# A change to a kernel

A Trainium2 kernel in raw Bass. Each change is traced through the code before it is run; then its result is given, and at the end why.

## The inputs

From the reference program:

~~~python
D_MODEL = 1024
BATCH = 1
SEQ = 512
DEPTH = 2
N_A_LAYERS = DEPTH // 2
N_B_LAYERS = DEPTH - N_A_LAYERS
PLE_DIM = 256
D_FF = 4 * D_MODEL
NORM_EPS = 1e-6
RWKV_HEAD = 64
RWKV_HEADS = D_MODEL // RWKV_HEAD
DECAY_LORA = max(32, int(round(D_MODEL ** 0.5 * 1.8 / 32)) * 32)
AAA_LORA = max(32, int(round(D_MODEL ** 0.5 * 1.8 / 32)) * 32)
GATE_LORA = max(32, int(round(0.6 * D_MODEL ** 0.8 / 32)) * 32)
GN_EPS = 64e-5
DIFF_HEAD = 64
DIFF_HEADS = D_MODEL // (2 * DIFF_HEAD)
DIFF_QK = DIFF_HEADS * 2 * DIFF_HEAD
DIFF_V = DIFF_HEADS * 2 * DIFF_HEAD
Q_BLOCK = 128
N_BUCKETS = 32
MAX_DIST = 128
kernel_name = "yoco_rwkv7_diffattn_hybrid"
_drawn_inputs = setup_inputs
def setup_inputs(seed: int = 0) -> dict:
    key = jax.random.key(seed)
    ks = iter(jax.random.split(key, 40))
    nrm = lambda shape, s: jax.random.normal(next(ks), shape, jnp.float32) * s
    uni = lambda shape, lo, hi: jax.random.uniform(next(ks), shape, jnp.float32, lo, hi)
    D, NA, NB = D_MODEL, N_A_LAYERS, N_B_LAYERS
    return {
        "x": nrm((BATCH, SEQ, D), 1.0),
        "p": nrm((DEPTH, BATCH, SEQ, PLE_DIM), 1.0),
        "norm_g": 1.0 + nrm((DEPTH, 3, D), 0.05),
        "mlp_w1": nrm((DEPTH, D, D_FF), D ** -0.5),
        "mlp_w2": nrm((DEPTH, D_FF, D), D_FF ** -0.5),
        "ple_w_up": nrm((DEPTH, PLE_DIM, D), PLE_DIM ** -0.5),
        "ple_w_gate": nrm((DEPTH, D, D), D ** -0.5),
        "rwkv_mix": uni((NA, 6, D), 0.0, 1.0),
        "rwkv_w_rkvo": nrm((NA, 4, D, D), D ** -0.5),
        "rwkv_w0": uni((NA, D), -4.0, 1.0),
        "rwkv_w1": nrm((NA, D, DECAY_LORA), D ** -0.5),
        "rwkv_w2": nrm((NA, DECAY_LORA, D), 0.5 * DECAY_LORA ** -0.5),
        "rwkv_a0": nrm((NA, D), 0.1),
        "rwkv_a1": nrm((NA, D, AAA_LORA), D ** -0.5),
        "rwkv_a2": nrm((NA, AAA_LORA, D), AAA_LORA ** -0.5),
        "rwkv_g1": nrm((NA, D, GATE_LORA), D ** -0.5),
        "rwkv_g2": nrm((NA, GATE_LORA, D), GATE_LORA ** -0.5),
        "rwkv_k_k": 0.85 + nrm((NA, D), 0.05),
        "rwkv_k_a": 1.0 + nrm((NA, D), 0.05),
        "rwkv_r_k": nrm((NA, RWKV_HEADS, RWKV_HEAD), 0.1),
        "rwkv_ln_w": 1.0 + nrm((NA, D), 0.05),
        "rwkv_ln_b": nrm((NA, D), 0.02),
        "kv_norm_g": 1.0 + nrm((D,), 0.05),
        "w_k_shared": nrm((D, DIFF_QK), D ** -0.5),
        "w_v_shared": nrm((D, DIFF_V), D ** -0.5),
        "k_norm_g": 1.0 + nrm((DIFF_HEAD,), 0.05),
        "diff_w_q": nrm((NB, D, DIFF_QK), D ** -0.5),
        "diff_q_norm_g": 1.0 + nrm((NB, DIFF_HEAD), 0.05),
        "diff_lam": nrm((NB, 4, DIFF_HEAD), 0.1),
        "diff_subln_g": 1.0 + nrm((NB, 2 * DIFF_HEAD), 0.05),
        "diff_w_o": nrm((NB, DIFF_V, D), DIFF_V ** -0.5),
        "rel_bias": nrm((N_BUCKETS, DIFF_HEADS), 0.5),
    }
def setup_inputs(seed=0):
    import zlib
    import numpy as np
    out = dict(_drawn_inputs(seed))
    spreads = {}
    factors = {'rwkv_w1': 2.931,
     'rwkv_w2': 2.918,
     'rwkv_a0': 2.71,
     'rwkv_k_k': 4.864,
     'rwkv_ln_b': 4.792,
     'kv_norm_g': 2.918,
     'k_norm_g': 5.953,
     'diff_q_norm_g': 5.622,
     'diff_lam': 7.351,
     'diff_subln_g': 3.316}
    for name, (base, spread) in spreads.items():
        noise = np.random.default_rng([zlib.crc32(name.encode()), seed]).standard_normal(out[name].shape)
        drawn = base * np.exp(spread * noise) if base else spread * noise
        out[name] = __import__('jax').numpy.asarray(drawn.astype(out[name].dtype))
    for name, factor in factors.items():
        out[name] = (out[name] * factor).astype(out[name].dtype)
    return out
~~~

## The kernel

This version passes the check below. Parts that the changes do not touch are left out, as marked.

~~~python
import math
from contextlib import ExitStack
import numpy as np
import concourse.bass as bass
from concourse import mybir
F32 = mybir.dt.float32
F32R = mybir.dt.float32r
ALU = mybir.AluOpType
ACT = mybir.ActivationFunctionType
AX = mybir.AxisListType
P = 128
D = 1024
S = 512
CT = D // P
TT = S // P
FF = 4 * D
PLE = 256
HD = 64
CH = 64
QUAD = 4
# ... lines 21 to 23 left out
LAMBDA_INIT = 0.8 - 0.6 * math.exp(-0.3)
KAPPA = math.exp(-0.5)
NEG = -1.0e30
NORM_EPS, GN_EPS = 1e-6, 64e-5
(V_N00, V_N01, V_N02, V_N10, V_N11, V_N12, V_KV, V_MIX, _1, _2, _3, _4, _5,
 V_W0, V_A0, V_KK, V_KA, V_LNW, V_LNB, V_RK) = range(20)
NV = 20
MIX_R, MIX_W, MIX_K, MIX_V, MIX_A, MIX_G = range(6)
# ... lines 32 to 38 stand in the diff
C_CEN = C_IDS + CH
C_SEL = C_CEN + P
C_EXP = C_SEL + 32
C_HOT = C_EXP + D
C_ALL = C_HOT + 640
def shape_constants():
# ... lines 45 to 49 left out
    for lv in range(LEVELS):
# ... lines 51 to 53 left out
        c[:, C_LVL + lv * P:C_LVL + (lv + 1) * P] = low
        c[:, C_LVS + lv * CH:C_LVS + (lv + 1) * CH] = low[:, :CH] + low[:, CH:]
    s, t = (i % CH)[:, None], np.arange(CH)[None, :]
    c[:, C_IDS:C_IDS + CH] = s == t
# ... lines 58 to 63 stand in the diff
        c[h, C_EXP + h * HD:C_EXP + (h + 1) * HD] = 1
# ... lines 65 to 74 left out
class Link:
    def __init__(self, eng, sem):
        self.eng, self.sem, self.n = eng, sem, 0
    def mark(self, ins):
        ins.then_inc(self.sem, 1)
        self.n = self.n + 1
    def wait(self):
        self.eng.wait_ge(self.sem, self.n)
# ... lines 83 to 85 left out
N_W1, N_A1, N_G1, N_WA2, N_K, N_R, N_V, N_G2, N_WO = 0, 1, 2, 3, 4, 8, 12, 16, 17
L_MLP = (21, 74)
N_KS, N_VS, N_Q, N_DO = 58, 62, 66, 70
N_ALL = 111
X_W, X_A, X_G, X_K, X_R, X_V, X_Y, X_M0, X_P0, X_KV, X_Q, X_O, X_M1, X_P1 = (8 * i for i in range(14))
def trunk(nc, x, p, norm_g, mlp_w1, mlp_w2, ple_w_up, ple_w_gate, rwkv_mix, rwkv_w_rkvo, rwkv_w0, rwkv_w1,
# ... lines 92 to 96 left out
    with ctx:
# ... lines 98 to 100 left out
        def at(name, offset, shape, dtype=F32):
            size = int(np.prod(shape[1:])) * 4
            assert offset + size <= slab_bytes, (name, offset, size)
            return nc.alloc_sbuf_tensor_at(name, shape, dtype, offset=base + offset)
        W_RAW, W_HI, W_LO, XH, XL, XX = 0, 16384, 32768, 49152, 65536, 81920
        ST, HIDH, HIDL, RSTD, TMP, CST = 98432, 180352, 186496, 192640, 194688, 202880
# ... lines 107 to 111 left out
        X = at("X", XX, [P, CT, S + 4])
        lora_h = at("lora_h", HIDH, [P, 3, S], F32R)
        lora_l = at("lora_l", HIDL, [P, 3, S], F32R)
        rstd = at("rstd", RSTD, [P, S])
        tmp = at("tmp", TMP, [P, 4, S])
# ... lines 117 to 122 stand in the diff
        eps_n, eps_g, eps_0 = small[:, 84:85], small[:, 85:86], small[:, 86:87]
# ... lines 124 to 137 stand in the diff
        gn_c = at("gn_c", ST + 3 * 16384, [P, C_HOT - C_CEN])
        centre, head_sel, head_exp = gn_c[:, 0:P], gn_c[:, P:P + 32], gn_c[0:D // HD, P + 32:]
        prep_a = at("prep_a", HIDH, [P, S])
        prep_b = at("prep_b", HIDL, [P, S])
# ... lines 142 to 162 left out
        VT = at("VT", ST + 32768, [P, CT, TT, P])
# ... lines 164 to 168 left out
        hot = at("hot", ST + 65536, [P, 640])
        relb = at("relb", ST + 69632, [P, 8])
        bvec = at("bvec", ST + 73728, [8, 640])
        lrow = at("lrow", HIDH + 4096, [P, 4, HD])
# ... lines 173 to 185 stand in the diff
            hid_f hid_hi hid_rdy sq_rdy p_tr p_hi p_rdy sig upd far_row bv_mm bv_ev
            qk_sq qk_ps qk_rt qk_n v_tr v_ev s_mm lg pexp rec scaled at_rdy at_tr at_ev o_mm o_cp o_sq o_ps o_rt o_rs ob_ps o_f
# ... lines 188 to 193 stand in the diff
            return PV[:, c, v:v + 1]
        def block_rows(w, m2):
            return w.rearrange("(k p) n -> p k n", p=P)[:, :, bass.ds(m2 * 256, 256)]
        block = ctx.enter_context(nc.Block())
# ... lines 198 to 204 stand in the diff
            def load(n, par, parts):
                for dst, src in parts:
                    sp.dma_start(dst, src).then_inc(raw[par], 16)
# ... lines 208 to 288 left out
        def _(pool):
            def low(n, par, rng, first):
                pool.wait_ge(s.w_hi, n + 1)
                if not first:
                    pool.wait_ge(s.pe_step, 8 * (n - 1))
# ... lines 294 to 299 stand in the diff
            def lows(n0, n1):
# ... lines 301 to 305 left out
            link = Link(pool, s.pool_link)
# ... lines 307 to 353 left out
        def _(pe):
            mm = pe.matmul
# ... lines 356 to 364 left out
            pe.wait_ge(s.cst_in, 16)
            pe.wait_ge(s.rows_in, 160)
            for c in range(CT):
# ... lines 368 to 387 stand in the diff
                    if x_base is not None:
                        pe.wait_ge(s.x_ready, x_base + k + 1)
                    if hook and k in hook:
                        hook[k]()
                    for m in range(width):
# ... lines 393 to 401 stand in the diff
            dense_block(2, 0, 0, 2, X_G)
            pe.wait_ge(s.w_lo, 4)
            pe.wait_ge(s.lora_rdy, 1)
            for g in range(8):
# ... lines 406 to 413 left out
                for m in range(2):
                    c = (2 * g + m) % 8
                    w = (whi[r, 1, c * P:(c + 1) * P], wlo[r, 1, c * P:(c + 1) * P])
                    ins = three(pb[2 * pair + m][:, :], 3, w, (lora_h[r, 0, :], lora_l[r, 0, :]), True, True)
                ins.then_inc(s.pe_step, 1)
# ... lines 419 to 428 stand in the diff
                elif t < 6:
                    pe.wait_ge(s.dense_a, 20 + 2 * (t - 1))
                elif t < 10:
                    pe.wait_ge(s.dense_v, 2 * (t - 5))
# ... lines 433 to 439 stand in the diff
            pe.wait_ge(s.bd_zero, 6)
            pe.wait_ge(s.set_zero, 8)
            pe.wait_ge(s.inv_in, 16)
            def score(q, i):
# ... lines 444 to 450 left out
                for u in range(QUAD):
                    t = slice(tokens.start + u * CH, tokens.start + (u + 1) * CH)
                    ins = mm(pb[3 + 2 * (q % 2) + i][:, u * P:(u + 1) * P], src[:, u, :], St[:, LW:R_ + 1, q // 2, t],
                             start=True, stop=True)
                ins.then_inc(s.sc_mm, 1)
            def turn(q, i):
# ... lines 457 to 460 left out
                for u in range(QUAD):
                    ins = pe.transpose(pb[2][:, u * P:(u + 1) * P], (Bbd, Kbd, Vbd)[i][:, u, :], ident)
                ins.then_inc(s.tr_mm, 1)
            def level_p(q, lv):
# ... lines 465 to 472 left out
                for u in range(QUAD):
                    T = (id_st, Pst[par][:, u, :])[lv] if lv < 2 else Tst[par][:, u, :]
# ... lines 475 to 493 left out
            def chain_z(o, j):
                oB, oK, oV, oLak, oLrb, oLrk, oTiT, oA = sets[o % 3]
                J = 4 * o + j
# ... lines 497 to 512 left out
            def chain_h(o, j):
                oB, oK, oV, oLak, oLrb, oLrk, oTiT, oA = sets[o % 3]
                J = 4 * o + j
# ... lines 516 to 633 left out
            def proj(n0, x_base, ev0, hook=None):
                for b in range(4):
                    if b >= 2:
                        pe.wait_ge(s.dense_v, ev0 + 2 * (b - 1))
                    dense_block(n0 + b, (n0 + b) % 2, b % 2, 2, x_base if b == 0 else None, hook if b == 0 else None)
# ... lines 639 to 676 left out
            def ple(layer, n, x_base, ev_a, ev0):
                pe.wait_ge(s.w_lo, n + 1)
                pe.wait_ge(s.p_rdy, 2 * (layer + 1))
                pe.wait_ge(s.dense_v, ev0)
                for m in range(CT):
                    if m >= 4:
                        pe.wait_ge(s.dense_a, ev_a + m - 3)
                    for k in range(2):
                        ins = three(pb[m % 4][:, :], n, wslice(n % 2, k * 1024 + m * P), (lora_h[:, k, :], lora_l[:, k, :]),
                                    k == 0, k == 1)
                    ins.then_inc(s.pe_step, 1)
                norm_total(4)
                for b in range(4):
                    if b < 2:
                        pe.wait_ge(s.dense_a, ev_a + 6 + 2 * b)
                    else:
                        pe.wait_ge(s.dense_v, ev0 + 2 * (b - 1))
                    dense_block(n + 1 + b, (n + 1 + b) % 2, b % 2, 2, x_base if b == 0 else None)
# ... lines 695 to 703 left out
                def f():
                    for i in (i0, i0 + 1):
                        pe.wait_ge(s.qk_sq, i + 1)
                        if i == 0:
                            pe.wait_ge(s.bv_ev, 2)
                        if i >= 2:
                            pe.wait_ge(s.qk_rt, i - 1)
                        mm(pb[4 + i % 2][:, :], bones, tmp[:, i % 2, :], start=True, stop=True).then_inc(s.qk_ps, 1)
                return f
            def v_turn(i0):
                def f():
                    for i in (i0, i0 + 1):
                        pe.wait_ge(s.dense_v, 80 + i + 1)
                        if i >= 2:
                            pe.wait_ge(s.v_ev, i - 1)
                        for t in range(TT):
                            ins = pe.transpose(pb[6 + i % 2][:, t * P:(t + 1) * P], tmp[:, 2 + i % 2, t * P:(t + 1) * P], ident)
                        ins.then_inc(s.v_tr, 1)
# ... lines 722 to 787 left out
            for c in range(CT):
# ... lines 789 to 791 left out
                for t in range(TT):
                    ins = pe.transpose(pb[4 + c % 4][:, t * P:(t + 1) * P], X[:, c, t * P:(t + 1) * P], ident)
                ins.then_inc(s.fin_tr, 1)
        @block.scalar
# ... lines 796 to 802 stand in the diff
                             (vrows[7:13, :], rwkv_mix[0]), (vrows[13:14, :], rwkv_w0), (vrows[14:15, :], rwkv_a0),
                             (vrows[15:16, :], rwkv_k_k), (vrows[16:17, :], rwkv_k_a), (vrows[17:18, :], rwkv_ln_w),
                             (vrows[18:19, :], rwkv_ln_b), (vrows[19:20, :], rwkv_r_k.rearrange("o h n -> o (h n)"))):
                act.dma_start(dst, src).then_inc(s.rows_in, 16)
            for i, src in ((0, row(k_norm_g)), (1, diff_q_norm_g)):
                for h in range(2):
                    act.dma_start(hrows[i:i + 1, h * HD:(h + 1) * HD], src).then_inc(s.hrows_in, 16)
# ... lines 810 to 815 stand in the diff
                    act.wait_ge(s.pe_step, 8 * (n - 1))
                A(whi[:, par, rng], wraw[:, par, rng], ACT.Copy).then_inc(s.w_hi, 1)
            def split_high(k, src, gain, free):
                if free is not None:
                    act.wait_ge(s.pe_step, free + k + 1)
                if gain is None:
                    A(xh[:, k, :], src, ACT.Copy).then_inc(s.x_hi, 1)
                else:
                    A(xh[:, k, :], src, ACT.Copy, scale=gain).then_inc(s.x_hi, 1)
# ... lines 825 to 868 stand in the diff
                A(rstd[:, :], pb[m][:, :], ACT.Sigmoid).then_inc(s.dense_a, 1)
                act.wait_ge(s.dense_a, 3 + m)
                A(lora_h[:, 1 + m, :], rstd[:, :], ACT.Copy).then_inc(s.lora_hi, 1)
            for g in range(8):
                act.wait_ge(s.pe_step, 24 + g + 1)
                for m in range(2):
                    c = (2 * g + m) % 8
                    kind, bias = (LW, V_W0) if g < 4 else (A_, V_A0)
# ... lines 877 to 909 stand in the diff
            act.wait_ge(s.set_zero, 8)
            act.wait_ge(s.dense_v, 8)
# ... lines 912 to 938 left out
            def decayed(o, j):
                J = 4 * o + j
# ... lines 941 to 947 left out
            def take_u(o, j):
                J = 4 * o + j
# ... lines 950 to 1018 left out
            def square(c, slot, src_sem, src_count):
# ... lines 1020 to 1026 stand in the diff
                    if n0 == N_WO or b:
                        high(n0 + b + 1, (n0 + b + 1) % 2)
                    for m in range(2):
                        square(2 * b + m, m, s.dense_v, ev0 + 2 * b + m + 1)
# ... lines 1031 to 1059 left out
            def ple(layer, n, gain, free, ni):
                splits(gain, free)
                high(n + 1, (n + 1) % 2)
                for m in range(CT):
                    act.wait_ge(s.pe_step, 8 * n + m + 1)
                    A(UP[:, m, :], pb[m % 4][:, :], ACT.Copy).then_inc(s.dense_a, 1)
                norm_root(ni)
                for b in range(4):
                    if n + 2 + b < N_ALL:
                        high(n + 2 + b, (n + b) % 2)
                    for m in range(2):
                        c = 2 * b + m
                        act.wait_ge(s.dense_v, 64 + 88 * layer + c + 1)
                        A(tmp[:, m, :], tmp[:, m, :], ACT.Sigmoid).then_inc(s.sig, 1)
                    if layer == 0:
                        for m in range(2):
# ... lines 1076 to 1089 stand in the diff
                if i >= 2:
                    act.wait_ge(s.qk_n, i - 1)
                A(tmp[:, i % 2, :], dst[:, i % 8, :], ACT.Square).then_inc(s.qk_sq, 1)
# ... lines 1093 to 1126 left out
            def exps(i):
# ... lines 1128 to 1131 left out
                for m in range(2):
                    k = 2 * (i % 2) + m
                    A(Pr[i % 2][:, m, 0:w], Lg[i % 2][:, m, 0:w], ACT.Exp, bias=st_n[:, k:k + 1], scale=-1.0,
                      accum_out=st_l[:, k:k + 1]).then_inc(s.pexp, 1)
# ... lines 1136 to 1158 left out
            A(rstd[0:8, :], pb[7][0:8, :], ACT.Sqrt, bias=eps_n[0:8, :], scale=1.0 / P).then_inc(s.o_rt, 1)
            act.wait_ge(s.pe_step, 8 * N_DO)
            for h in range(8):
                act.wait_ge(s.o_f, h + 1)
# ... lines 1163 to 1171 stand in the diff
                    .then_inc(s.fin_ev, 1)
        @block.vector
        def _(dve):
            link = Link(dve, s.vec_link)
            tt, stt, ts = dve.tensor_tensor, dve.scalar_tensor_tensor, dve.tensor_scalar
            dve.memset(eps_n, NORM_EPS).then_inc(s.vec_link, 1)
            dve.memset(eps_g, GN_EPS).then_inc(s.vec_link, 1)
# ... lines 1179 to 1228 stand in the diff
                        mixed(k + 1)
                    dve.wait_ge(s.mix_b, 8 * i + k + 1)
                    low(k, tmp[:, 2 + k % 2, :], 8 * i + k)
# ... lines 1232 to 1284 stand in the diff
            for t in (MnT[0], MnT[1], *(sets[k][i] for k in range(3) for i in (3, 6))):
                dve.memset(t[:, :, :], 0.0).then_inc(s.set_zero, 1)
            dve.wait_ge(s.set_zero, 8)
            dve.wait_ge(s.inv_in, 16)
# ... lines 1289 to 1319 left out
            def state(o, j):
                J = 4 * o + j
# ... lines 1322 to 1380 left out
            for c in range(CT):
# ... lines 1382 to 1391 left out
                tt(tmp[:, 2 + c % 2, :], t, pb[6 + c % 2][:, :], ALU.mult).then_inc(s.y_fin, 1)
                if c:
                    low(c - 1, tmp[:, 2 + (c - 1) % 2, :], X_Y + c - 1)
            dve.wait_ge(s.y_fin, CT)
# ... lines 1396 to 1418 stand in the diff
                for k in range(CT):
                    dve.wait_ge(s.x_hi, base + k + 1)
                    stt(xl[:, k, :], X[:, k, 0:S], vec(k, gain), xh[:, k, :].bitcast(F32), ALU.mult, ALU.subtract)\
                        .then_inc(s.x_ready, 1)
            def mlp(layer, n0, ev0):
                for half in range(2):
# ... lines 1425 to 1444 left out
                    if half == 1:
                        for k in range(2):
# ... lines 1447 to 1453 stand in the diff
                            residual(2 * g + m, pb[2 * (g % 2) + m][:, :])
# ... lines 1455 to 1457 left out
            def ple(layer, n, gain, base, ni):
# ... lines 1459 to 1465 stand in the diff
                        tt(tmp[:, m, :], pb[2 * (b % 2) + m][:, :], rstd[:, :], ALU.mult).then_inc(s.dense_v, 1)
                    for m in range(2):
                        c = 2 * b + m
                        dve.wait_ge(s.sig, 8 * layer + c + 1)
                        dve.wait_ge(s.dense_a, 36 + 8 * layer + c + 1)
                        link(tt(tmp[:, m, :], tmp[:, m, :], UP[:, c, :], ALU.mult))
                        residual(c, tmp[:, m, :], s.upd)
                        if layer == 0:
# ... lines 1474 to 1486 stand in the diff
            dve.tensor_copy(bvec[:, S:640], pb[6][0:8, 0:128]).then_inc(s.bv_ev, 1)
# ... lines 1488 to 1520 left out
            def logits(i):
# ... lines 1522 to 1526 left out
                for m in range(2):
                    k = 2 * (i % 2) + m
                    dve.wait_ge(s.s_mm, 2 * i + m + 1)
                    dve.tensor_tensor_reduce(out=Lg[i % 2][:, m, 0:w], in0=pb[2 * (i % 2) + m][:, 0:w], in1=bias,
                                             scale=-1.0, scalar=3.0e38, op0=ALU.add, op1=ALU.min,
                                             accum_out=st_n[:, k:k + 1]).then_inc(s.lg, 1)
# ... lines 1533 to 1553 left out
            for h in range(8):
# ... lines 1555 to 1557 left out
                if h >= 2:
                    dve.wait_ge(s.x_ready, X_O + h - 1)
                stt(tmp[:, 2 + h % 2, :], QT[:, h, :], subg, pb[4 + h % 4][:, :], ALU.mult, ALU.mult).then_inc(s.o_f, 1)
                if h:
# ... lines 1562 to 1572 stand in the diff
        "diff_q_norm_g", "diff_lam", "diff_subln_g", "diff_w_o", "rel_bias"]
def build(nc, shapes):
    args = [nc.dram_tensor(f"in_{n}_dram", shape, F32, kind="ExternalInput").ap() for n, shape in shapes]
# ... lines 1576 to 1587 left out
~~~

## The check

Each version is built for the chip and then run in the instruction-level simulator with its race detector on. The run must end, and the outputs must be finite and agree with the reference within bounds. A version can fail by a data race, a semaphore race, a deadlock, NaN or inf, wrong values, a read of memory that it has not written, or a refusal by the build. The simulator fills memory that was never written with NaN and refuses most reads of bytes that still belong to an earlier tile.

## Change 1, to the kernel above

~~~diff
--- before.py
+++ after.py
@@ -32,7 +32,8 @@
 C_ID, C_BONES, C_ONES = 0, 128, 256
 C_LVL = 384
 C_TRS = C_LVL + LEVELS * P
-C_SEG = C_TRS + 2 * CH
+C_EX2 = C_TRS + 2 * CH
+C_SEG = C_EX2 + P
 C_END = C_SEG + S
 C_LVS = C_END
 C_IDS = C_LVS + LEVELS * CH
@@ -58,6 +59,8 @@
     c[:, C_TRS:C_TRS + CH] = s < t
     c[:, C_TRS + CH:C_TRS + 2 * CH] = s <= t
     c[:, C_SEG:C_SEG + S] = (np.arange(S) % CH != 0)[None, :]
+    c[::32, C_EX2:C_EX2 + HD] = 1
+    c[16::32, C_EX2 + HD:C_EX2 + P] = 1
     c[:, C_CEN:C_CEN + P] = np.eye(P) - ((i[:, None] // HD) == (i[None, :] // HD)) / HD
     c[i, C_SEL + 14 + i // HD] = 1
     for h in range(D // HD):
@@ -117,6 +120,7 @@
         cst = at("cst", CST, [P, C_END])
         PV = at("PV", CST + 4 * C_END, [P, CT, NV])
         small = at("small", CST + 4 * C_END + 4 * CT * NV, [P, 224])
+        x_ss, x_rms = small[:, 4:8], small[:, 112:116]
         hv = small[:, 0:4]
         omka = small[:, 12:20]
         gC = small[:, 20:84]
@@ -124,14 +128,12 @@
         lamf = small[:, 87:88]
         st_m, st_n, st_l, st_r, st_c = (small[:, 88 + 4 * k:92 + 4 * k] for k in range(5))
         lamw = small[:, 108:112]
-        omix = small[:, 112:160]
-        omix3 = omix.rearrange("p (c m) -> p c m", m=6)
         subg = small[:, 160:161]
         qg8 = small[:, 161:162]
         one_col = small[:, 162:178]
         St = at("St", ST, [P, 5, CT, S])
         LW, R_, K_, A_, V_ = range(5)
-        xtok = at("xtok", ST + 4 * 16384, [P, TT, D])
+        xtok = at("xtok", ST + 2 * 16384, [P, TT, D])
         vrows = at("vrows", ST + 3 * 16384, [NV, D])
         hrows = at("hrows", ST + 3 * 16384 + 4096, [3, P])
         xtok2 = at("xtok2", ST, [P, TT, D])
@@ -173,13 +175,14 @@
         OT = at("OT", ST, [P, TT, D])
         pb = [ctx.enter_context(nc.psum_tensor(f"pb{i}", [P, S], F32)) for i in range(8)]
         ident = cst[:, C_ID:C_ID + P]
+        ex2 = cst[:, C_EX2:C_EX2 + P]
         bones = cst[:, C_BONES:C_BONES + P]
         ones = cst[:, C_ONES:C_ONES + P]
         id_st = inv_c[:, LEVELS * CH:]
-        names = """inv_in gnc_in raw0 raw1 w_hi w_lo pe_step cst_in x_in rows_in hrows_in x2_in p_in lam_in hot_in
-            rel_in bvec_out strip_in out_st x_tr xt_cp xt_sq par_tr par_ev small_set gains lam_s lam_e lam_rdy
-            h_ready mix_a mix_b x_hi x_ready acc norm_ps norm_rt dense_a dense_v act_link vec_link pool_link
-            lora_hi lora_rdy g_cum exps kk_sq kk_ps kk_rt prep
+        names = """inv_in gnc_in raw0 raw1 w_hi w_lo pe_step cst_in cst2_in x_in0 x_in1 x_in2 x_in3 rows_in hrows_in x2_in p_in lam_in hot_in
+            rel_in bvec_out strip_in out_st x_tr x_sq x_rt x_rs x_dg dx par_tr par_ev small_set gains lam_s lam_e lam_rdy
+            h_ready x_edge mix_b x_hi x_ready acc norm_ps norm_rt dense_a dense_v act_link vec_link pool_link
+            lora_hi lora_rdy g_cum dec exps kk_sq kk_ps kk_rt kk_rs kb_ps kn prep
             bd_a bd_p bd_zero set_zero sc_mm sc_ev mn_rdy tr_mm tr_ev p_mm0 p_mm1 p_ev0 p_ev1 t_mm0 t_mm1 t_ev0 t_ev1
             tt_mm0 tt_mm1 tt_ev0 tt_ev1 ch z_ev h_ev hg y_mm y_ev
             mu_mm yc_rdy gn_sq gn_ps gn_rt gn_rs rb_ps pr_rdy bon_ps bon_v y_fin x2_tr x2_cp
@@ -188,6 +191,7 @@
             fin_tr fin_ev""".split()
         sem = {n: ctx.enter_context(nc.semaphore(n)) for n in names}
         s = type("Sems", (), sem)
+        s.x_in = [sem[f"x_in{t}"] for t in range(TT)]
         s.p_mm, s.p_ev, s.t_mm, s.t_ev, s.tt_mm, s.tt_ev = (
             (sem[n + "0"], sem[n + "1"]) for n in ("p_mm", "p_ev", "t_mm", "t_ev", "tt_mm", "tt_ev"))
         def vec(c, v):
@@ -198,7 +202,7 @@
         @block.sync
         def _(sp):
             for t in range(TT):
-                sp.dma_start(xtok[:, t, :], x[0, t * P:(t + 1) * P, :]).then_inc(s.x_in, 16)
+                sp.dma_start(xtok[:, t, :], x[0, t * P:(t + 1) * P, :]).then_inc(s.x_in[t], 16)
             raw = (s.raw0, s.raw1)
             def slot_free(n):
                 sp.wait_ge(s.w_lo, n - 1)
@@ -294,6 +298,11 @@
                 pool.tensor_tensor(wlo[:, par, rng], wraw[:, par, rng], whi[:, par, rng].bitcast(F32),
                                    ALU.subtract).then_inc(s.w_lo, 1)
             low(0, 0, slice(0, 1024), True)
+            for k in range(CT):
+                pool.wait_ge(s.h_ready, k + 1)
+                if k == 0:
+                    pool.wait_ge(s.x_edge, 1)
+                pool.tensor_tensor(St[:, V_, k, :], X[:, k, 3:3 + S], X[:, k, 4:4 + S], ALU.subtract).then_inc(s.dx, 1)
             low(1, 1, slice(0, 1024), True)
             low(2, 0, slice(0, 2048), False)
             low(3, 1, slice(0, 1024), False)
@@ -368,20 +377,19 @@
                 pe.transpose(pb[7][:, c * NV:(c + 1) * NV], vrows[:, c * P:(c + 1) * P], ident[0:NV, 0:NV])
             pe.wait_ge(s.hrows_in, 80)
             pe.transpose(pb[7][:, CT * NV:CT * NV + 3], hrows[:, :], ident[0:3, 0:3]).then_inc(s.par_tr, 1)
-            pe.wait_ge(s.x_in, 64)
+            pe.wait_ge(s.x_dg, TT)
             for c in range(CT):
                 if c == 7:
-                    pe.wait_ge(s.xt_sq, 1)
+                    pe.wait_ge(s.par_ev, 2)
                 for t in range(TT):
-                    ins = pe.transpose(pb[c % 7][:, t * P:(t + 1) * P], xtok[:, t, c * P:(c + 1) * P], ident)
+                    ins = mm(pb[c][:, t * P:(t + 1) * P], xtok[:, t, c * P:(c + 1) * P], rstd[:, t * P:(t + 1) * P],
+                             start=True, stop=True)
                 ins.then_inc(s.x_tr, 1)
             norms = [0]
             def norm_total(bank):
                 norms[0] += 1
                 pe.wait_ge(s.acc, 8 * norms[0])
                 mm(pb[bank][:, :], ones, tmp[:, 3, :], start=True, stop=True).then_inc(s.norm_ps, 1)
-            pe.wait_ge(s.xt_sq, 5)
-            norm_total(4)
             def dense_block(n, par, pair, width=2, x_base=None, hook=None, rows=None):
                 pe.wait_ge(s.w_lo, n + 1)
                 for k in range(CT):
@@ -393,9 +401,7 @@
                         ins = three(pb[2 * pair + m][:, :], n, wslice(par, k * P * width + m * P), xs(k),
                                     k == 0, k == CT - 1)
                     ins.then_inc(s.pe_step, 1)
-            pe.wait_ge(s.xt_cp, 8)
-            pe.wait_ge(s.xt_sq, 8)
-            pe.wait_ge(s.par_ev, 2)
+            pe.wait_ge(s.h_ready, 3)
             dense_block(0, 0, 0, 1, X_W)
             dense_block(1, 1, 1, 1, X_A)
             pe.wait_ge(s.dense_a, 1)
@@ -419,10 +425,21 @@
             def kk_total(c):
                 def f():
                     pe.wait_ge(s.kk_sq, c + 1)
-                    if c >= 2:
-                        pe.wait_ge(s.kk_rt, c - 1)
-                    mm(pb[4 + c % 2][:, :], bones, tmp[:, c % 2, :], start=True, stop=True).then_inc(s.kk_ps, 1)
+                    j = c % 4
+                    mm(pb[4 + c // 4][32 * j:32 * j + 32, :], bones[:, 0:P:4], tmp[:, c % 2, :], start=True, stop=True)\
+                        .then_inc(s.kk_ps, 1)
                 return f
+            def kk_spread(c):
+                def f():
+                    pe.wait_ge(s.kk_rs, 1 + c // 4)
+                    if c >= 3:
+                        pe.wait_ge(s.kn, c - 2)
+                    r = slice(32 * (c % 4), 32 * (c % 4) + 32)
+                    mm(pb[(6, 7, 4)[c % 3]][:, :], ex2[r, :], rstd[r, :], start=True, stop=True).then_inc(s.kb_ps, 1)
+                return f
+            hooks = {1: {3: kk_total(0), 4: kk_total(1)}, 2: {3: kk_total(2), 4: kk_total(3)},
+                     3: {3: kk_total(4), 4: kk_total(5)}, 4: {1: kk_spread(0), 2: kk_spread(1), 3: kk_total(6), 4: kk_total(7), 5: kk_spread(2)},
+                     5: {4: kk_spread(3)}, 6: {3: kk_spread(4), 4: kk_spread(5), 6: kk_spread(6)}, 8: {4: kk_spread(7)}}
             for t in range(12):
                 if t < 2:
                     pe.wait_ge(s.dense_a, 18 + 2 * t)
@@ -433,7 +450,7 @@
                 else:
                     pe.wait_ge(s.dense_a, 28 + 2 * (t - 9))
                 dense_block(N_K + t, t % 2, 1 - t % 2, 2, {0: X_K, 4: X_R, 8: X_V}.get(t),
-                            {3: kk_total(t - 1)} if 1 <= t <= 8 else None)
+                            hooks.get(t))
             pe.wait_ge(s.dense_a, 36)
             pe.wait_ge(s.prep, CT)
             pe.wait_ge(s.dense_v, 8)
@@ -796,7 +813,7 @@
         def _(act):
             A = act.activation
             raw = (s.raw0, s.raw1)
-            act.dma_start(cst[:, :], consts[:, 0:C_END]).then_inc(s.cst_in, 16)
+            act.dma_start(cst[:, 0:C_LVL], consts[:, 0:C_LVL]).then_inc(s.cst_in, 16)
             def row(a):
                 return a.rearrange("(o n) -> o n", o=1)
             for dst, src in ((vrows[0:6, :], norm_g.rearrange("a b n -> (a b) n")), (vrows[6:7, :], row(kv_norm_g)),
@@ -810,6 +827,7 @@
             act.dma_start(hrows[2:3, :], diff_subln_g).then_inc(s.hrows_in, 16)
             act.dma_start(lrow[:, :, :], bass.AP(diff_lam.tensor, diff_lam.offset, [[0, P], [HD, 4], [1, HD]]))\
                .then_inc(s.lam_in, 16)
+            act.dma_start(cst[:, C_LVL:C_END], consts[:, C_LVL:C_END]).then_inc(s.cst2_in, 16)
             def high(n, par, rng=slice(0, 2048), first=False):
                 act.wait_ge(raw[par], 16 * (n - par) + 32)
                 if not first:
@@ -825,44 +843,40 @@
             def norm_root(i):
                 act.wait_ge(s.norm_ps, i)
                 A(rstd[:, :], pb[4][:, :], ACT.Sqrt, bias=eps_n, scale=1.0 / D).then_inc(s.norm_rt, 1)
+            act.wait_ge(s.lam_s, 1)
+            A(lamw[:, 2:4], lamw[:, 0:2], ACT.Exp).then_inc(s.lam_e, 1)
+            for t in range(TT):
+                act.wait_ge(s.x_in[t], 16)
+                if t >= 2:
+                    act.wait_ge(s.x_sq, t - 1)
+                A(tmp[:, 2 * (t % 2):2 * (t % 2) + 2, :].rearrange("p a b -> p (a b)"), xtok[:, t, :], ACT.Square,
+                  accum_out=x_ss[:, t:t + 1]).then_inc(s.x_sq, 1)
+            act.wait_ge(s.x_sq, TT)
+            act.wait_ge(s.small_set, 1)
+            A(x_rms, x_ss, ACT.Sqrt, bias=eps_n, scale=1.0 / D).then_inc(s.x_rt, 1)
+            high(0, 0, slice(0, 1024), True)
+            act.wait_ge(s.par_ev, 2)
             for c in range(CT):
                 act.wait_ge(s.x_tr, c + 1)
-                A(X[:, c, 4:4 + S], pb[c % 7][:, :], ACT.Copy).then_inc(s.xt_cp, 1)
-                if c >= 2:
-                    act.wait_ge(s.acc, c - 1)
-                A(tmp[:, c % 2, :], pb[c % 7][:, :], ACT.Square).then_inc(s.xt_sq, 1)
-            high(0, 0, slice(0, 1024), True)
-            high(1, 1, slice(0, 1024), True)
-            act.wait_ge(s.small_set, 1)
-            norm_root(1)
-            act.wait_ge(s.lam_s, 1)
-            A(lamw[:, 2:4], lamw[:, 0:2], ACT.Exp).then_inc(s.lam_e, 1)
-            def mixes(i, mix, free):
-                def product(k):
-                    if i == 0:
-                        act.wait_ge(s.h_ready, k + 1)
-                    if 8 * i + k >= 2:
-                        act.wait_ge(s.mix_b, 8 * i + k - 1)
-                    A(pb[6 + k % 2][:, :], X[:, k, 3:3 + S], ACT.Copy, scale=vec(k, V_MIX + mix)).then_inc(s.mix_a, 1)
-                product(0)
+                A(X[:, c, 4:4 + S], pb[c][:, :], ACT.Copy, scale=vec(c, V_N00)).then_inc(s.h_ready, 1)
+                if c == 3:
+                    high(1, 1, slice(0, 1024), True)
+            def mixes(i, free):
                 for k in range(CT):
-                    if k + 1 < CT:
-                        product(k + 1)
                     act.wait_ge(s.mix_b, 8 * i + k + 1)
                     split_high(k, tmp[:, 2 + k % 2, :], None, free)
-            mixes(0, MIX_W, None)
-            mixes(1, MIX_A, 0)
-            act.wait_ge(s.norm_rt, 1)
-            act.wait_ge(s.h_ready, 8)
+            mixes(0, None)
+            mixes(1, 0)
+            act.wait_ge(s.pe_step, 8)
             A(rstd[0:64, :], pb[0][0:64, :], ACT.Tanh).then_inc(s.dense_a, 1)
             high(2, 0)
-            mixes(2, MIX_G, 8 * 1)
+            mixes(2, 8 * 1)
             act.wait_ge(s.pe_step, 16)
             A(rstd[64:128, :], pb[2][64:128, :], ACT.Copy).then_inc(s.dense_a, 1)
             high(3, 1, slice(0, 1024))
             act.wait_ge(s.dense_a, 2)
             A(lora_h[:, 0, :], rstd[:, :], ACT.Copy).then_inc(s.lora_hi, 1)
-            mixes(3, MIX_K, 8 * 2)
+            mixes(3, 8 * 2)
             high(4, 0)
             for m in range(2):
                 act.wait_ge(s.lora_rdy, 1 + m)
@@ -877,33 +891,62 @@
                     A(St[:, kind, c, :], pb[2 * (1 - g % 2) + m][:, :], ACT.Sigmoid, bias=vec(c, bias))\
                         .then_inc(s.dense_a, 1)
             high(5, 1)
-            def prep_act(c):
+            def decay_before(c):
+                act.wait_ge(s.g_cum, 2 * c + 2)
+                A(St[:, LW, c, :], (prep_a, prep_b)[c % 2][:, :], ACT.Exp, scale=-KAPPA).then_inc(s.dec, 1)
+            def kk_square(c):
+                if c >= 2:
+                    act.wait_ge(s.kk_ps, c - 1)
+                act.wait_ge(s.dense_a, 20 + c + 1)
+                A(tmp[:, c % 2, :], St[:, K_, c, :], ACT.Square, scale=vec(c, V_KK)).then_inc(s.kk_sq, 1)
+            def kk_root(i):
+                act.wait_ge(s.kk_ps, 4 * i + 4)
+                if i:
+                    act.wait_ge(s.kb_ps, 4)
+                A(rstd[:, :], pb[4 + i][:, :], ACT.Sqrt, bias=eps_0).then_inc(s.kk_rt, 1)
+            def decays(c):
+                act.wait_ge(s.g_cum, 16)
+                act.wait_ge(s.dec, 8)
                 if c >= 2:
                     act.wait_ge(s.prep, c - 1)
-                act.wait_ge(s.dense_a, 20 + c + 1)
-                A(tmp[:, c % 2, :], St[:, K_, c, :], ACT.Square, scale=vec(c, V_KK)).then_inc(s.kk_sq, 1)
-                act.wait_ge(s.g_cum, 2 * c + 2)
-                A(prep_b[:, :], rstd[:, :], ACT.Exp, scale=KAPPA).then_inc(s.exps, 1)
-                A(St[:, LW, c, :], prep_a[:, :], ACT.Exp, scale=-KAPPA).then_inc(s.exps, 1)
-                A(St[:, R_, c, :], rstd[:, :], ACT.Exp, scale=-KAPPA).then_inc(s.exps, 1)
-                A(gC[:, c * 8:(c + 1) * 8], rstd[:, CH - 1:S:CH], ACT.Exp, scale=-KAPPA).then_inc(s.exps, 1)
-                act.wait_ge(s.kk_ps, c + 1)
-                A(tmp[:, c % 2, :], pb[4 + c % 2][:, :], ACT.Sqrt, bias=eps_0).then_inc(s.kk_rt, 1)
+                A((prep_a, prep_b)[c % 2][:, :], St[:, R_, c, :], ACT.Exp, scale=KAPPA).then_inc(s.exps, 1)
+                A(gC[:, c * 8:(c + 1) * 8], St[:, R_, c, CH - 1:S:CH], ACT.Exp, scale=-KAPPA).then_inc(s.exps, 1)
+                act.wait_ge(s.exps, 3 * c + 2)
+                A(St[:, R_, c, :], St[:, R_, c, :], ACT.Exp, scale=-KAPPA).then_inc(s.exps, 1)
             for t in range(12):
                 n = N_K + t
                 if t == 3:
-                    mixes(4, MIX_R, 8 * (N_K + 3))
+                    kk_root(0)
+                    mixes(4, 8 * (N_K + 3))
                 if t == 7:
-                    mixes(5, MIX_V, 8 * (N_R + 3))
+                    mixes(5, 8 * (N_R + 3))
                 if t < 4 or t >= 8:
                     kind, c = (K_, 2 * t) if t < 4 else (V_, 2 * (t - 8))
                     act.wait_ge(s.pe_step, 8 * (n + 1))
                     for m in range(2):
                         A(St[:, kind, c + m, :], pb[2 * (1 - t % 2) + m][:, :], ACT.Copy).then_inc(s.dense_a, 1)
+                if t < 4:
+                    kk_square(2 * t)
+                    kk_square(2 * t + 1)
                 if n + 2 < N_G2:
                     high(n + 2, t % 2)
-                if t < 8:
-                    prep_act(t)
+                if t < 4:
+                    if t == 0:
+                        for c in range(CT):
+                            decay_before(c)
+                    if t == 3:
+                        decays(0)
+                        decays(1)
+                elif t == 4:
+                    decays(2)
+                    decays(3)
+                elif t == 5:
+                    kk_root(1)
+                    decays(4)
+                    decays(5)
+                elif t == 8:
+                    decays(6)
+                    decays(7)
             act.wait_ge(s.pe_step, 8 * N_G2)
             act.wait_ge(s.prep, CT)
             act.wait_ge(s.bd_zero, 6)
@@ -1020,7 +1063,8 @@
                 i = squares[0]
                 squares[0] += 1
                 act.wait_ge(src_sem, src_count)
-                act.wait_ge(s.acc, 8 + i - 1)
+                if i >= 2:
+                    act.wait_ge(s.acc, i - 1)
                 A(tmp[:, slot, :], X[:, c, 0:S], ACT.Square).then_inc(s.sq_rdy, 1)
             def proj(n0, ev0):
                 for b in range(4):
@@ -1076,14 +1120,14 @@
                             square(2 * b + m, 2, s.upd, 2 * b + m + 1)
             proj(N_WO, 8)
             splits(V_N01, 8 * 20)
-            norm_root(2)
+            norm_root(1)
             mlp(0, L_MLP[0], 16)
-            ple(0, L_MLP[0] + 32, V_N02, 8 * (L_MLP[0] + 23), 3)
+            ple(0, L_MLP[0] + 32, V_N02, 8 * (L_MLP[0] + 23), 2)
             act.wait_ge(s.upd, 8)
             act.dma_start(hot[:, :], consts[:, C_HOT:C_HOT + 640]).then_inc(s.hot_in, 16)
             act.dma_start(relb[0:BUCKETS, :], rel_bias).then_inc(s.rel_in, 16)
             splits(V_KV, 8 * 57)
-            norm_root(4)
+            norm_root(3)
             def head_square(i):
                 dst = KT if i < 8 else QT
                 act.wait_ge(s.dense_v, 72 + i + 1 if i < 8 else 88 + i - 8 + 1)
@@ -1163,9 +1207,9 @@
                 split_high(h, tmp[:, 2 + h % 2, :], None, None)
             proj(N_DO, 96)
             splits(V_N11, 8 * 73)
-            norm_root(5)
+            norm_root(4)
             mlp(1, L_MLP[1], 104)
-            ple(1, L_MLP[1] + 32, V_N12, 8 * (L_MLP[1] + 23), 6)
+            ple(1, L_MLP[1] + 32, V_N12, 8 * (L_MLP[1] + 23), 5)
             for c in range(CT):
                 act.wait_ge(s.fin_tr, c + 1)
                 A(OT[:, :, c * P:(c + 1) * P], pb[4 + c % 4][:, :].rearrange("p (t d) -> p t d", d=P), ACT.Copy)\
@@ -1179,50 +1223,42 @@
             link.n = 2
             dve.wait_ge(s.vec_link, 2)
             dve.memset(eps_0, 0.0).then_inc(s.small_set, 1)
-            link(dve.memset(X[:, :, 0:4], 0.0))
+            dve.memset(X[:, :, 0:4], 0.0).then_inc(s.x_edge, 1)
+            dve.wait_ge(s.lam_in, 16)
+            link(tt(lrow[:, 0:2, :], lrow[:, 0:4:2, :], lrow[:, 1:4:2, :], ALU.mult))
+            dve.tensor_reduce(lamw[:, 0:2], lrow[:, 0:2, :], AX.X, ALU.add).then_inc(s.lam_s, 1)
             dve.wait_ge(s.par_tr, 1)
             dve.tensor_copy(PV[:, :, :], pb[7][:, 0:CT * NV].rearrange("p (c v) -> p c v", v=NV)).then_inc(s.par_ev, 1)
             dve.tensor_copy(hv[:, 0:3], pb[7][:, CT * NV:CT * NV + 3]).then_inc(s.par_ev, 1)
             dve.wait_ge(s.par_ev, 2)
             link(ts(omka, PV[:, :, V_KA], -1.0, 1.0, ALU.mult, ALU.add))
-            link(ts(omix3, PV[:, :, V_MIX:V_MIX + 6], -1.0, 1.0, ALU.mult, ALU.add))
             link(ts(qg8, hv[:, 1:2], HD ** -0.5, None, ALU.mult))
             link(ts(subg, hv[:, 2:3], 1.0 - LAMBDA_INIT, None, ALU.mult))
             link(dve.memset(one_col, 0.0))
             link(dve.memset(one_col[:, 8:9], 1.0))
-            link(dve.memset(tmp[:, 3, :], 0.0))
-            for c in range(CT):
-                dve.wait_ge(s.xt_sq, c + 1)
-                if c:
-                    dve.wait_ge(s.acc, c)
-                tt(tmp[:, 3, :], tmp[:, 3, :], tmp[:, c % 2, :], ALU.add).then_inc(s.acc, 1)
-            dve.wait_ge(s.lam_in, 16)
-            link(tt(lrow[:, 0:2, :], lrow[:, 0:4:2, :], lrow[:, 1:4:2, :], ALU.mult))
-            dve.tensor_reduce(lamw[:, 0:2], lrow[:, 0:2, :], AX.X, ALU.add).then_inc(s.lam_s, 1)
+            dve.wait_ge(s.x_rt, 1)
+            dve.reciprocal(x_rms, x_rms).then_inc(s.x_rs, 1)
+            dve.wait_ge(s.x_rs, 1)
+            dve.wait_ge(s.cst_in, 16)
+            for t in range(TT):
+                ts(rstd[:, t * P:(t + 1) * P], ident, x_rms[:, t:t + 1], None, ALU.mult).then_inc(s.x_dg, 1)
+            dve.wait_ge(s.lam_e, 1)
+            link(tt(lamf, lamw[:, 2:3], lamw[:, 3:4], ALU.subtract))
+            link(ts(lamf, lamf, LAMBDA_INIT, None, ALU.add))
             def norm_finish(i):
                 dve.wait_ge(s.norm_rt, i)
                 link(dve.reciprocal(rstd[:, :], rstd[:, :]))
-            norm_finish(1)
-            for c in range(CT):
-                dve.wait_ge(s.xt_cp, c + 1)
-                stt(X[:, c, 4:4 + S], X[:, c, 4:4 + S], vec(c, V_N00), rstd[:, :], ALU.mult, ALU.mult)\
-                    .then_inc(s.h_ready, 1)
-            dve.wait_ge(s.h_ready, 8)
-            dve.wait_ge(s.lam_e, 1)
-            link(tt(lamf, lamw[:, 2:3], lamw[:, 3:4], ALU.subtract))
-            link(ts(lamf, lamf, LAMBDA_INIT, None, ALU.add))
             def low(k, src, n):
                 dve.wait_ge(s.x_hi, n + 1)
                 tt(xl[:, k, :], src, xh[:, k, :].bitcast(F32), ALU.subtract).then_inc(s.x_ready, 1)
-            def mixes(i, mix, free):
+            def mixes(i, mix):
                 def mixed(k):
-                    dve.wait_ge(s.mix_a, 8 * i + k + 1)
+                    if i == 0:
+                        dve.wait_ge(s.dx, k + 1)
                     if 8 * i + k >= 2:
                         dve.wait_ge(s.x_ready, 8 * i + k - 1)
-                    stt(tmp[:, 2 + k % 2, :], X[:, k, 4:4 + S], omix3[:, k, mix:mix + 1], pb[6 + k % 2][:, :],
-                        ALU.mult, ALU.add).then_inc(s.mix_b, 1)
-                if i == 0:
-                    dve.wait_ge(s.norm_ps, 1)
+                    stt(tmp[:, 2 + k % 2, :], St[:, V_, k, :], vec(k, V_MIX + mix), X[:, k, 4:4 + S], ALU.mult, ALU.add)\
+                        .then_inc(s.mix_b, 1)
                 mixed(0)
                 for k in range(CT):
                     if k + 1 < CT:
@@ -1232,53 +1268,71 @@
             def lora_low(k):
                 dve.wait_ge(s.lora_hi, k + 1)
                 tt(lora_l[:, k, :], rstd[:, :], lora_h[:, k, :].bitcast(F32), ALU.subtract).then_inc(s.lora_rdy, 1)
-            mixes(0, MIX_W, None)
-            mixes(1, MIX_A, None)
-            mixes(2, MIX_G, None)
+            mixes(0, MIX_W)
+            mixes(1, MIX_A)
+            mixes(2, MIX_G)
             lora_low(0)
-            mixes(3, MIX_K, None)
+            mixes(3, MIX_K)
             lora_low(1)
             lora_low(2)
+            def log_decays(c):
+                if c == 0:
+                    dve.wait_ge(s.cst2_in, 16)
+                    dve.wait_ge(s.lora_rdy, 3)
+                dve.wait_ge(s.dense_a, 4 + c + 1)
+                dve.tensor_tensor_scan(St[:, R_, c, :], cst[:, C_SEG:C_SEG + S], St[:, LW, c, :], 0.0, ALU.mult, ALU.add)\
+                    .then_inc(s.g_cum, 1)
+                dve.wait_ge(s.g_cum, 2 * c + 1)
+                if c >= 2:
+                    dve.wait_ge(s.dec, c - 1)
+                tt((prep_a, prep_b)[c % 2][:, :], St[:, R_, c, :], St[:, LW, c, :], ALU.subtract).then_inc(s.g_cum, 1)
+            def kk_invert(i):
+                dve.wait_ge(s.kk_rt, i + 1)
+                link(ts(rstd[:, :], rstd[:, :], 1e-12, None, ALU.max))
+                dve.reciprocal(rstd[:, :], rstd[:, :]).then_inc(s.kk_rs, 1)
             def prep(c):
-                lw, r, k, a = (St[:, kind, c, :] for kind in (LW, R_, K_, A_))
-                dve.wait_ge(s.dense_a, 20)
+                lw, k, a = (St[:, kind, c, :] for kind in (LW, K_, A_))
+                kn, pa, inv = tmp[:, 0, :], tmp[:, 1, :], (prep_a, prep_b)[c % 2][:, :]
                 if c == 0:
-                    dve.wait_ge(s.lora_rdy, 3)
-                if c:
+                    dve.wait_ge(s.dense_a, 28)
+                    dve.wait_ge(s.kk_ps, 8)
+                else:
                     dve.wait_ge(s.prep, c)
-                    dve.wait_ge(s.exps, 4 * c)
-                dve.tensor_tensor_scan(rstd[:, :], cst[:, C_SEG:C_SEG + S], lw, 0.0, ALU.mult, ALU.add).then_inc(s.g_cum, 1)
-                dve.wait_ge(s.g_cum, 2 * c + 1)
-                tt(prep_a[:, :], rstd[:, :], lw, ALU.subtract).then_inc(s.g_cum, 1)
-                kn = tmp[:, c % 2, :]
-                dve.wait_ge(s.kk_rt, c + 1)
-                link(ts(kn, kn, 1e-12, None, ALU.max))
-                link(dve.reciprocal(kn, kn))
-                link(stt(kn, k, vec(c, V_KK), kn, ALU.mult, ALU.mult))
-                dve.wait_ge(s.exps, 4 * c + 4)
-                link(stt(lw, kn, -1.0, lw, ALU.mult, ALU.mult))
-                link(ts(prep_a[:, :], a, vec(c, V_KA), omka[:, c:c + 1], ALU.mult, ALU.add))
-                link.mark(tt(k, k, prep_a[:, :], ALU.mult))
+                dve.wait_ge(s.kb_ps, c + 1)
+                stt(kn, k, vec(c, V_KK), pb[(6, 7, 4)[c % 3]][:, :], ALU.mult, ALU.mult).then_inc(s.kn, 1)
+                link.mark(ts(pa, a, vec(c, V_KA), omka[:, c:c + 1], ALU.mult, ALU.add))
+                dve.wait_ge(s.kn, c + 1)
+                link.mark(stt(lw, kn, -1.0, lw, ALU.mult, ALU.mult))
+                link.wait()
+                link.mark(tt(k, k, pa, ALU.mult))
                 link(tt(a, a, kn, ALU.mult))
-                link.mark(tt(a, a, prep_b[:, :], ALU.mult))
-                tt(k, k, prep_b[:, :], ALU.mult).then_inc(s.prep, 1)
+                dve.wait_ge(s.exps, 3 * c + 3)
+                link.mark(tt(a, a, inv, ALU.mult))
+                tt(k, k, inv, ALU.mult).then_inc(s.prep, 1)
             def r_tiles(b):
                 dve.wait_ge(s.pe_step, 8 * (N_R + b + 1))
                 for m in range(2):
                     c = 2 * b + m
-                    dve.wait_ge(s.exps, 4 * c + 3)
+                    dve.wait_ge(s.exps, 3 * c + 3)
                     tt(St[:, R_, c, :], St[:, R_, c, :], pb[2 * (1 - b % 2) + m][:, :], ALU.mult).then_inc(s.dense_v, 1)
-            for t in range(12):
-                if t == 3:
-                    mixes(4, MIX_R, None)
-                if t == 7:
-                    mixes(5, MIX_V, None)
-                if t < 8:
-                    prep(t)
-                if 4 <= t < 7:
-                    r_tiles(t - 4)
-                if t == 8:
-                    r_tiles(3)
+            for c in range(CT):
+                log_decays(c)
+            kk_invert(0)
+            mixes(4, MIX_R)
+            prep(0)
+            prep(1)
+            r_tiles(0)
+            prep(2)
+            prep(3)
+            kk_invert(1)
+            r_tiles(1)
+            prep(4)
+            prep(5)
+            r_tiles(2)
+            mixes(5, MIX_V)
+            prep(6)
+            prep(7)
+            r_tiles(3)
             dve.wait_ge(s.prep, 8)
             dve.wait_ge(s.vec_link, link.n)
             dve.wait_ge(s.pe_step, 8 * N_G2)
@@ -1396,23 +1450,25 @@
             low(CT - 1, tmp[:, 3, :], X_Y + CT - 1)
             squares = [0]
             def clear_acc(i):
-                dve.wait_ge(s.norm_ps, i - 1)
+                if i > 1:
+                    dve.wait_ge(s.norm_ps, i - 1)
                 link(dve.memset(tmp[:, 3, :], 0.0))
             def add_square(slot):
                 i = squares[0]
                 squares[0] += 1
                 dve.wait_ge(s.sq_rdy, i + 1)
-                dve.wait_ge(s.acc, 8 + i)
+                if i:
+                    dve.wait_ge(s.acc, i)
                 tt(tmp[:, 3, :], tmp[:, 3, :], tmp[:, slot, :], ALU.add).then_inc(s.acc, 1)
             def residual(c, b, sem=s.dense_v, old=None):
                 tt(X[:, c, 0:S], X[:, c, 0:S] if old is None else old, b, ALU.add).then_inc(sem, 1)
             def proj(n0, i):
-                dve.wait_ge(s.x_ready, (X_Y if i == 2 else X_O) + CT)
+                dve.wait_ge(s.x_ready, (X_Y if i == 1 else X_O) + CT)
                 clear_acc(i)
                 for b in range(4):
                     dve.wait_ge(s.pe_step, 8 * (n0 + b + 1))
                     for m in range(2):
-                        residual(2 * b + m, pb[2 * (b % 2) + m][:, :], old=St[:, K_, 2 * b + m, :] if i == 2 else None)
+                        residual(2 * b + m, pb[2 * (b % 2) + m][:, :], old=St[:, K_, 2 * b + m, :] if i == 1 else None)
                     for m in range(2):
                         add_square(m)
             def splits(gain, base):
@@ -1447,7 +1503,7 @@
                             dve.wait_ge(s.p_hi, 2 * layer + k + 1)
                             tt(lora_l[:, k, :], pb[5 + k][:, :], lora_h[:, k, :].bitcast(F32), ALU.subtract).then_inc(s.p_rdy, 1)
                         dve.wait_ge(s.hid_rdy, h0 + 16)
-                        clear_acc(3 + 3 * layer)
+                        clear_acc(2 + 3 * layer)
                     for g in range(4):
                         dve.wait_ge(s.pe_step, 8 * (m0 + 2 * g + 2))
                         for m in range(2):
@@ -1459,7 +1515,7 @@
                 splits(gain, base)
                 norm_finish(ni)
                 if layer == 0:
-                    clear_acc(4)
+                    clear_acc(3)
                 for b in range(4):
                     dve.wait_ge(s.pe_step, 8 * (n + 2 + b))
                     for m in range(2):
@@ -1474,13 +1530,13 @@
                             add_square(2)
                     dve.wait_ge(s.upd, 8 * layer + 2 * b + 2)
             dve.wait_ge(s.x2_cp, 8)
-            proj(N_WO, 2)
+            proj(N_WO, 1)
             splits(V_N01, X_M0)
-            norm_finish(2)
+            norm_finish(1)
             mlp(0, L_MLP[0], 16)
-            ple(0, L_MLP[0] + 32, V_N02, X_P0, 3)
+            ple(0, L_MLP[0] + 32, V_N02, X_P0, 2)
             splits(V_KV, X_KV)
-            norm_finish(4)
+            norm_finish(3)
             dve.memset(relb[BUCKETS:BUCKETS + 1, :], NEG).then_inc(s.far_row, 1)
             dve.wait_ge(s.bv_mm, 1)
             dve.tensor_copy(bvec[:, 0:S], pb[5][0:8, 0:S]).then_inc(s.bv_ev, 1)
@@ -1562,11 +1618,11 @@
                     low(h - 1, tmp[:, 2 + (h - 1) % 2, :], X_O + h - 1)
             dve.wait_ge(s.o_f, 8)
             low(7, tmp[:, 3, :], X_O + 7)
-            proj(N_DO, 5)
+            proj(N_DO, 4)
             splits(V_N11, X_M1)
-            norm_finish(5)
+            norm_finish(4)
             mlp(1, L_MLP[1], 104)
-            ple(1, L_MLP[1] + 32, V_N12, X_P1, 6)
+            ple(1, L_MLP[1] + 32, V_N12, X_P1, 5)
 _INS = ["x", "p", "norm_g", "mlp_w1", "mlp_w2", "ple_w_up", "ple_w_gate", "rwkv_mix", "rwkv_w_rkvo", "rwkv_w0",
         "rwkv_w1", "rwkv_w2", "rwkv_a0", "rwkv_a1", "rwkv_a2", "rwkv_g1", "rwkv_g2", "rwkv_k_k", "rwkv_k_a",
         "rwkv_r_k", "rwkv_ln_w", "rwkv_ln_b", "kv_norm_g", "w_k_shared", "w_v_shared", "k_norm_g", "diff_w_q",
~~~

### Trace

1. Hunks in order.
- Constants: `C_EX2` (128 columns) enters before `C_SEG`; `cst` grows by 512 bytes.
- Buffers: `x_ss`, `x_rms` in `small`; `omix` removed; `xtok` moves from the V_ part of St to the K_ part.
- Semaphores: x_in0..3, cst2_in, x_sq/x_rt/x_rs/x_dg, dx, x_edge, dec, kk_rs, kb_ps and kn are added; x_in, xt_cp, xt_sq and mix_a go.
- sp: one semaphore per x tile.
- Pool: `dx` writes St[V_].
- PE: x transposes become matmuls against a diagonal in `rstd`; kk_total packs into quadrants of pb[4], pb[5]; kk_spread uses pb[6], pb[7], pb[4]; hooks are new.
- ACT: constants DMA split, new norm, mixes without products, decay work cut into pieces.
- DVE: diagonal, mixes from St[V_], log_decays, kk_invert, new prep, new order.
- Norm indices drop by one, and acc counts drop by 8.

2. Space. `cst` ends at C_END; PV takes 640 bytes and `small` 896. LEVELS and `slab_bytes` are left out. With LEVELS = 6, C_END = 384+768+128+128+512 = 1920, so the end is 202880+7680+640+896 = 212096, below about 212,800 by about 700 bytes. The printed lines give no overflow, but the true total cannot be formed.

3. First norm. ACT squares tile t into tmp 0:2 or 2:4, waiting `x_sq` t-1 from t = 2, with sums in `x_ss`. After `x_sq` 4 and `small_set` 1 it takes the Sqrt into `x_rms`. DVE waits `x_rt` 1, inverts, waits `x_rs` 1 and `cst_in` 16, then writes four 128-column pieces of `rstd`. PE waits `x_dg` 4. Each matmul gives xtok^T times diag, which is channels by tokens, scaled. `ident` lies in columns 0:128, inside the first DMA piece. The order holds.

4. Do pb[7] and `x_rms` clash with older holders? pb[7] holds parameter transposes, and `par_ev` 2 is waited at c == 7. `x_rms` at 112:116 lies between lamw (108:112) and subg (160). Neither clashes.

5. ACT evacuates pb[c] with the gain into X and increments `h_ready`. PE waits `h_ready` 3 before dense blocks 0 (pb[0]) and 1 (pb[2]); block 2 uses pb[0] and pb[1]. All three are read out by then. Pool waits `h_ready` k+1 and `x_edge` 1 before dx, covering column 3.

6. Could St[V_] be overwritten while mixes still read it? The last reader is mixes(5). ACT writes V_ at t = 8 after `pe_step` 8*(N_V+1); that block needs all X_V `x_ready` counts, which follow every `mix_b`. Those writes are ordered after the reads. `xtok` in K_ is similarly finished before K_ copies begin, since PE runs the x matmuls before N_K.

7. Deadlock around lam and norm. ACT first waits `lam_s`; DVE reaches that after its memsets and `lam_in`, whose DMA ACT issued earlier. DVE later waits `lam_e`, which ACT increments right afterwards. No cycle.

8. kk packing. bones[:, 0:P:4] has 32 columns, 16 per head; output rows 32j..32j+31 carry head 0 in the first 16 and head 1 in the rest. ex2 has ones at rows 0, 32, 64, 96 for columns 0:64 and at 16, 48, 80, 112 for columns 64:128. The spread returns the right head in each half. The Trainium skill lists tile positions 0/32/64/96 for such operands and says `first_mm` clears only the written quadrants, so the four totals in one bank do not disturb each other. Spreads c = 0, 1, 2, 3 go to banks 6, 7, 4, 6, and spread 3 waits `kn` 1.

9. Hook counts. PE t = 1 needs `kk_sq` 1 and 2 from ACT t = 0; t = 2 needs 3 and 4 from ACT t = 1. kk_root(0) at ACT t = 3 waits `kk_ps` 4, given at PE t = 2. prep(0) waits `kk_ps` 8, given at PE t = 4, whose X_R inputs come from mixes(4), earlier on DVE. Spread 4 at t = 6 needs `kk_rs` 2 from kk_invert(1), after prep(3) and before r_tiles(1); kk_root(1) follows decays(3) on ACT. No loop found.

10. log_decays moved earlier. Old prep opened with `dve.wait_ge(s.dense_a, 20)`, that is, all 16 lora sigmoids. New code waits `dve.wait_ge(s.dense_a, 4 + c + 1)`. For c = 0 that is 5; for c = 1 it is 6; for c = 7 it is 12. dense_a counts run: tanh 1, copy 2, gate sigmoids 3 and 4, then LW chunks 5..12 (g = 0..3) and A chunks 13..20 (g = 4..7).
The write is `tt((prep_a, prep_b)[c % 2][:, :], St[:, R_, c, :], St[:, LW, c, :], ...)`. `prep_a = at("prep_a", HIDH, [P, S])` and `lora_h = at("lora_h", HIDH, [P, 3, S], F32R)`: prep_a is exactly the bytes of lora_h[:, 0, :]. prep_b at HIDL is lora_l[:, 0, :].

11. Who still reads those bytes? PE, in `for g in range(8)`, calls `three(..., (lora_h[r, 0, :], lora_l[r, 0, :]), True, True)` for every g. At dense_a = 5, only g = 0 is proven finished on PE, since ACT waited `pe_step` 25 for that sigmoid. g = 1..7 are not proven. g = 2 reuses g = 0's pair of banks, so it must follow both reads of that pair, the second giving dense_a 6.

12. Is there another wait that holds DVE? Before log_decays it runs mixes(3), lora_low(1) and lora_low(2), the last two needing `lora_hi` 2 and 3. ACT gives that before its g loop. `lora_rdy` 3 is DVE's own, and `cst2_in` is a DMA. The scan waits for ACT's `dense_a` 5, and `g_cum` 1 is DVE's own too. Nothing names PE past g = 0. ACT's loop after `lora_hi` 3 is 16 sigmoids of 512 columns, while DVE needs one subtraction, one scan and one subtraction before overwriting lora_h[:, 0]. So the write lands while later g blocks remain to be run.

13. Could partitions save it? prep_a covers all 128 partitions, and `r` is some row range inside them. At c = 1 prep_b overwrites lora_l[:, 0, :] the same way, with dense_a 6 as the only hold. Lines 406 to 413 are left out, but they are PE waits; making PE safe there would require PE to wait on a DVE event, and even so the data would already be destroyed.

14. Remaining places. decays(c) overwrites prep slots after `g_cum` 16 and `dec` 8, ordered. Later acc counts: squares index from 0 with `if i` guards, and norm_total counts from 1, so 8*1 matches proj at index 1. These agree.

15. Weighing. The certain fault is the lost dense_a 20 hold: DVE writes prep_a and prep_b over lora_h and lora_l while PE reads them for g = 1..7, unordered. Wrong decays and `a` values would follow, but the race detector is expected to stop first. Less likely is a builder refusal over space or the operands at partition 96. The forecast is a data race in SBUF.

Verdict before the run: it fails with a data race (chance of passing: 4 in 100).

### Result

The version read memory that it had not written, or went out of bounds.

~~~text
RuntimeError: Attempt to read data for sbuf tensor lora_h_55 (id: 13) accessed memory that's potentially conflicting with
  - prep_a_68 (line 107, 
~~~

## Trying a fix

Steps 10 and 11 found this. The cut message names `lora_h_55` as read and `prep_a_68` as the conflicting tensor; the direction fits. A repair can hold DVE's first `prep_a` write until `dense_a` 20. Program order then covers `prep_b`, and the scans into `R_` may stay early.

~~~diff
--- before.py
+++ after.py
@@ -1284,4 +1284,6 @@
                     .then_inc(s.g_cum, 1)
                 dve.wait_ge(s.g_cum, 2 * c + 1)
+                if c == 0:
+                    dve.wait_ge(s.dense_a, 20)
                 if c >= 2:
                     dve.wait_ge(s.dec, c - 1)
~~~

The twentieth `dense_a` follows ACT's wait for `pe_step` 32, so PE has finished all eight lora reads before either prep slot is written. ACT's sixteen sigmoids wait on no `g_cum`, so the printed lines give no loop; space is unchanged. The risk is a second fault that the early stop hid: a left-out reader of the later `cst` columns, or the new kk and decay counts. The printed counts agree, so a pass is likely. Chance of passing: 80 in 100.

The patched version passed the check.

The run confirms that the patch cures the fault; it was not run on a chip. "the scans into `R_` may stay early" holds for chunk 0 only: the new wait stands before the first subtraction, so in DVE's program order the scans of chunks 1 to 7 follow `dense_a` 20. That overlap is given up. A wait for `pe_step` 32 at that line would cover PE's reads without naming the last sigmoids.

## Why change 1 failed

Two names at one offset share bytes, so the new name's first write to those bytes must follow the last read of what the old one holds there. The aliased offsets in the code and the stated check decide the case. The old kernel's wait for `dense_a` 20 in `prep` protected these lines. A chip would likely be harmed: the Trainium skill's architecture overview says that engines run in parallel and that unsynced access to one memory is a real hazard.

The trace in hindsight. The forecast was a data race; the outcome is a refused memory read. Steps 10 and 11 reached the right lines and the missing wait. Step 15 went wrong: "the race detector is expected to stop first". It weighed the race report above the check's refusal of bytes that hold another tile's data, which a PE read after the DVE write would meet.

Step 12 also states timing as fact: "So the write lands while later g blocks remain to be run". The printed waits show only that it may.

Step 13 is muddled: safety does not need PE to wait on a DVE event. DVE has to wait for PE's last read, which `pe_step` 32 proves. The patched version gets that through `dense_a` 20.

To carry over. When a change moves a write to an earlier place or weakens its wait, list every name whose bytes overlap the written ones, whatever offset it starts at, and check that the waits left cover the last use, by each of those names, of what the written bytes hold; where two names share bytes, weigh the stale-tile refusal before the race report.
